# A change to a kernel

A Trainium2 kernel in raw Bass. Each change is traced through the code before it is run; then its result is given, and at the end why.

## The inputs

From the reference program:

~~~python
D_MODEL = 1024
BATCH = 1
SEQ = 128
DEPTH = 1
DEC_BATCH = 1
DEC_SEQ = 512
PAST_LEN = 128
GRID_W = 64
HEAD_DIM = 64
N_HEADS = 12
N_KV_HEADS = 4
GQA_GROUP = N_HEADS // N_KV_HEADS
ATTN_DIM = N_HEADS * HEAD_DIM
KV_DIM = N_KV_HEADS * HEAD_DIM
F_GROUPS = 4
F_HD = 64
F_DIM = F_GROUPS * F_HD
MIX_DIM = F_DIM + ATTN_DIM
IN_DIM = F_DIM + ATTN_DIM + 2 * KV_DIM
WINDOW = 128
Q_BLOCK = 128
ROPE_THETA = 10000.0
N_EXPERTS = 64
TOP_K = 8
N_EXPERT_GROUPS = 8
TOPK_GROUPS = 4
EXPERT_DIM = 256
SHARED_DIM = 256
ROUTED_SCALE = 2.5
MOE_BLOCK = 128
EPS = 1e-6
kernel_name = 'hybrid_fourier_swa_moe_diffusion_step'
_drawn_inputs = setup_inputs
def setup_inputs(seed: int = 0) -> dict:
    key = jax.random.key(seed)
    ks = jax.random.split(key, 24)
    f32 = jnp.float32
    def nrm(k, shape, scale):
        return jax.random.normal(k, shape, f32) * scale
    D = D_MODEL
    return {
        'x_prompt': nrm(ks[0], (BATCH, SEQ, D), 1.0),
        'x_sample': nrm(ks[1], (DEC_BATCH, DEC_SEQ, D), 1.0),
        'cache_k': nrm(ks[2], (DEC_BATCH, DEPTH, PAST_LEN, N_KV_HEADS, HEAD_DIM), 1.0),
        'cache_v': nrm(ks[3], (DEC_BATCH, DEPTH, PAST_LEN, N_KV_HEADS, HEAD_DIM), 1.0),
        'c': nrm(ks[4], (DEC_BATCH, D), 1.0),
        'c_ctx': nrm(ks[5], (D,), 1.0),
        'w_mod': nrm(ks[6], (DEPTH, D, 6 * D), 0.5 * D ** -0.5),
        'b_mod': nrm(ks[7], (DEPTH, 6 * D), 0.02),
        'norm1': 1.0 + nrm(ks[8], (DEPTH, D), 0.05),
        'w_in': nrm(ks[9], (DEPTH, D, IN_DIM), D ** -0.5),
        'w_fourier': nrm(ks[10], (DEPTH, F_GROUPS, F_HD, F_HD), F_HD ** -0.5),
        'sink': nrm(ks[11], (DEPTH, N_HEADS), 0.5),
        'w_out': nrm(ks[12], (DEPTH, MIX_DIM, D), MIX_DIM ** -0.5),
        'norm2': 1.0 + nrm(ks[13], (DEPTH, D), 0.05),
        'w_router': nrm(ks[14], (DEPTH, D, N_EXPERTS), D ** -0.5),
        'router_bias': nrm(ks[15], (DEPTH, N_EXPERTS), 0.01),
        'w_gate': nrm(ks[16], (DEPTH, N_EXPERTS, D, EXPERT_DIM), D ** -0.5),
        'w_up': nrm(ks[17], (DEPTH, N_EXPERTS, D, EXPERT_DIM), D ** -0.5),
        'w_down': nrm(ks[18], (DEPTH, N_EXPERTS, EXPERT_DIM, D), EXPERT_DIM ** -0.5),
        'ws_gate': nrm(ks[19], (DEPTH, D, SHARED_DIM), D ** -0.5),
        'ws_up': nrm(ks[20], (DEPTH, D, SHARED_DIM), D ** -0.5),
        'ws_down': nrm(ks[21], (DEPTH, SHARED_DIM, D), SHARED_DIM ** -0.5),
        'norm_f': 1.0 + nrm(ks[22], (D,), 0.05),
    }
def setup_inputs(seed=0):
    import zlib
    import numpy as np
    out = dict(_drawn_inputs(seed))
    spreads = {}
    factors = {'sink': 8.0}
    for name, (base, spread) in spreads.items():
        noise = np.random.default_rng([zlib.crc32(name.encode()), seed]).standard_normal(out[name].shape)
        drawn = base * np.exp(spread * noise) if base else spread * noise
        out[name] = __import__('jax').numpy.asarray(drawn.astype(out[name].dtype))
    for name, factor in factors.items():
        out[name] = (out[name] * factor).astype(out[name].dtype)
    return out
~~~

## The kernel

This version passes the check below. Parts that the changes do not touch are left out, as marked.

~~~python
from contextlib import ExitStack
import numpy as np
import concourse.bass as bass
from concourse import mybir
F32 = mybir.dt.float32
BF16 = mybir.dt.bfloat16
I32 = mybir.dt.int32
U32 = mybir.dt.uint32
ALU = mybir.AluOpType
ACT = mybir.ActivationFunctionType
AX = mybir.AxisListType.X
P = 128
D = 1024
KD = D // P
LAT = 4
T = 1 + LAT
NTOK = T * P
# ... lines 18 to 22 left out
E = 64
# ... lines 24 to 29 left out
R = 32
# ... lines 31 to 47 left out
TILES = tuple((n, u) for n, r in enumerate(ORDER) for u in range(UNITS[r]))
NQ = len(TILES) // 4
LAST = tuple((FIRST[n] + UNITS[r] - 1) // 4 for n, r in enumerate(ORDER))
XGROUPS = 14
XBLK = 4 * XGROUPS
NT = NQ + XBLK
SLOTS = 5
RBUF = 12
# ... lines 56 to 65 stand in the diff
    keep = np.zeros((P, C_N), np.float32)
    keep[:, C_ID:C_ID + P] = np.eye(P)
# ... lines 68 to 75 left out
    keep[:, C_COL] = a
    keep[:E, C_COL + 1] = key
# ... lines 78 to 83 stand in the diff
            tiles[ORDER[TILES[4 * b + j][0]], j, b] = 1.0
# ... lines 85 to 114 left out
def build(nc, x_prompt, x_sample, cache_k, cache_v, c, c_ctx, w_mod, b_mod, norm1, w_in, w_fourier, sink,
# ... lines 116 to 118 left out
    with ctx:
        def sb(name, shape, dt=F32):
# ... lines 121 to 127 stand in the diff
        xs = sb("xs", [P, T, D])
        reg_h = sb("reg_h", [P, 5120])
        reg_p = sb("reg_p", [P, 7680])
        reg_b = sb("reg_b", [P, 6144])
        reg_y = sb("reg_y", [P, 2560])
        def view(reg, off, *dims):
            n = int(np.prod(dims))
            v = reg[:, off:off + n]
            if len(dims) == 2:
                v = v.rearrange("p (a b) -> p a b", a=dims[0])
            if len(dims) == 3:
                v = v.rearrange("p (a b c) -> p a b c", a=dims[0], b=dims[1])
            return v
# ... lines 141 to 170 left out
        m_cs = view(reg_b, 4864, 2, 2, P)
        g1bc = view(ring, slot(0) + 4096, 2, D)
# ... lines 173 to 178 stand in the diff
        def halves(reg, off, n):
# ... lines 180 to 185 left out
        h2row = view(reg_y, 0, 2, D)
        b_oh = [halves(reg, off, 2 * TOPK * NT).rearrange("p (k v b) -> p k v b", k=TOPK, v=2)
                for reg, off in ((reg_h, 4224), (reg_y, 0))]
# ... lines 189 to 195 stand in the diff
        gm = view(reg_p, 6656, T, E)
        gate_s = view(reg_p, 6976, NQ + 1)
        gate_x = reg_p[:, 6976 + NQ:6976 + NQ + 1]
# ... lines 199 to 205 stand in the diff
        h_t = view(reg_y, 2048, 2, 2 * P)
        keep = sb("keep", [P, C_N])
        ident, ones, iota = keep[:, C_ID:C_ID + P], keep[:, C_ONE:C_ONE + P], keep[:, C_IOTA:C_IOTA + P]
# ... lines 209 to 248 left out
        ecol = view(reg_b, 3904, NT)
        pick = view(reg_b, 4224, 2, E)
# ... lines 251 to 266 left out
        shift = view(reg_b, 4832, E)
# ... lines 268 to 275 stand in the diff
        s_x = sem("tokens_in")
# ... lines 277 to 296 left out
        s_a2 = sem("a2_steps")
# ... lines 298 to 337 left out
        s_x2 = sem("outproj_read")
# ... lines 339 to 345 stand in the diff
        s_r = sem("logits_done")
        s_re = sem("logit_exp_ready")
        s_gm = sem("gates_ready")
        s_gmo = sem("gates_out")
        s_mm = sem("expert_mask_ready")
        s_rt = sem("routing_products_done")
# ... lines 352 to 362 left out
        s_tab = sem("tables_ready")
# ... lines 364 to 368 left out
        s_she = sem("shared_h_t_ready")
        s_shd = sem("shared_down_done")
        s_shm = sem("shared_gated")
        s_shx = sem("shared_added")
# ... lines 373 to 381 stand in the diff
        s_ht = sem("block_h_transposed")
        s_he = sem("block_h_t_ready")
        s_y = sem("block_down_done")
        s_ya = sem("block_y_by_act")
        s_yb = sem("block_y_by_dve")
        s_yo = [sem(f"scattered{i}") for i in range(2)]
        s_gc = sem("block_gates_ready")
        s_rowl = sem("last_token_row_in")
        s_du = sem("second_rows_summed_by_dve")
        s_zero = sem("zero_rows_out")
        s_kept = sem("kept_block_tokens_ready")
        s_epe = sem("extra_block_steps_by_pe")
        s_eact = sem("extra_block_steps_by_act")
        s_edve = sem("extra_block_steps_by_dve")
# ... lines 396 to 413 left out
        homes = (view(ring, slot(3), SLOT), view(ring, slot(0), SLOT), view(ring, slot(1), SLOT), view(reg_p, 0, SLOT),
                 view(ring, slot(2), SLOT))
# ... lines 416 to 419 left out
        def at_least(eng, s, value):
            if not isinstance(value, int) or value > 0:
                eng.wait_ge(s, value)
        def w_gu(home):
            return home[:, 0:4096].rearrange("p (w k f) -> p k w f", w=2, k=KD)
        def w_dn(home):
            return home[:, 4096:SLOT].rearrange("p (k n) -> p k n", k=2)
        n_even, n_odd = (NQ + 1) // 2, NQ // 2
# ... lines 428 to 452 left out
        KEPT = NQ - 2
        def scattered(b):
# ... lines 455 to 462 stand in the diff
        wmod_v = w_mod[0].rearrange("(p k) n -> p k n", p=P)
# ... lines 464 to 467 left out
        def _(sp):
# ... lines 469 to 524 left out
            def load_down(n, e):
                sp.dma_start(homes[n % SLOTS][:, 4096:SLOT], rows_of(wd_v, e)).then_inc(s_dn[n % SLOTS], 16)
# ... lines 527 to 529 left out
            sp.dma_start(ring[:, o + 4096:o + SLOT], ws_down[0].rearrange("(p k) n -> p (k n)", p=P)).then_inc(s_ring[SHARED], 16)
# ... lines 531 to 536 stand in the diff
# ... lines 537 to 542 left out
# ... lines 543 to 549 stand in the diff
                sp.wait_ge(s_g, LAST[n - SLOTS] + 1)
                load_gate_up(n, e[n])
            def next_down(n):
                sp.wait_ge(s_y, LAST[n - SLOTS] + 1)
# ... lines 554 to 565 left out
            groups = sp.value_load(trip[0:1, 0:1], min_val=0, max_val=XGROUPS)
            with sp.If(groups > 0):
                with sp.Fori(0, XGROUPS) as i:
                    with sp.If(i < groups):
# ... lines 570 to 576 stand in the diff
            sp.wait_ge(s_y, KEPT)
            sp.wait_ge(s_yo[0], 16 * (n_even - 1))
            sp.wait_ge(s_yo[1], groups * 64 + 16 * (n_odd - 1))
            sp.wait_ge(s_zero, 32)
# ... lines 581 to 599 left out
        def _(pool):
# ... lines 601 to 622 left out
            for cond in range(2):
                pool.tensor_tensor(a2bc[:, cond, :], a2bc[:, cond, :], n2bc, ALU.mult).then_inc(s_a2, 1)
# ... lines 625 to 717 stand in the diff
# ... lines 718 to 721 left out
            act.dma_start(keep[:], keep_c).then_inc(s_small, 16)
# ... lines 723 to 857 left out
            def shared_silu(t):
# ... lines 859 to 863 left out
                act.copy(up[:, t % 2, :], bank[2 + t % 2][:, F:2 * F])
# ... lines 865 to 875 stand in the diff
                act.copy(h2t[:, t, 0:4, :], bank[4][:, :].rearrange("p (a b) -> p a b", a=4)).then_inc(s_t2a, 1)
            logit_exp(T - 1)
            act.dma_start(nfbc, norm_f.rearrange("(a n) -> a n", a=1).to_broadcast([P, D])).then_inc(s_nf, 16)
            def shared_h_t(t):
                act.wait_ge(s_sht, t + 1)
                if t >= 2:
                    act.wait_ge(s_shd, t - 1)
                act.copy(h_t[:, t % 2, :], bank[4][:, 0:2 * P]).then_inc(s_she, 1)
# ... lines 884 to 890 stand in the diff
# ... lines 891 to 906 left out
# ... lines 907 to 928 stand in the diff
                act.activation(sg[:, p, :], bank[2 + p][:, 0:F], ACT.Silu).then_inc(s_sg, 1)
# ... lines 930 to 952 stand in the diff
            groups = act.value_load(trip[0:1, 0:1], min_val=0, max_val=XGROUPS)
            with act.If(groups > 0):
# ... lines 955 to 974 stand in the diff
            for t in range(T):
                act.wait_ge(s_x3, t + 1)
                act.activation(squared, xs[:, t, :], ACT.Square,
                               accum_out=ssq[:, 2 * T + t:2 * T + t + 1]).then_inc(s_ssq, 1)
# ... lines 979 to 982 left out
        def _(dve):
# ... lines 984 to 1183 left out
            for t in range(T):
# ... lines 1185 to 1205 left out
                if t == T - 1:
                    dve.wait_ge(s_h2a, T)
                    dve.tensor_tensor(h2row[:, t % 2, :], h2row[:, t % 2, :], sh2bc[:, cond, :], ALU.add).then_inc(s_h2, 1)
# ... lines 1209 to 1212 left out
            route(T - 2)
# ... lines 1214 to 1220 stand in the diff
# ... lines 1221 to 1224 left out
            dve.wait_ge(s_rt, 2)
# ... lines 1226 to 1229 left out
            link(dve.scalar_tensor_tensor(by_rank[0:E, 2, :], rank, scal[0:E, 0:1], iota[0:E, 0:E], ALU.is_equal, ALU.mult))
            dve.tensor_reduce(rank_e, by_rank[0:E, 2, :], AX, ALU.add).then_inc(s_ecol, 1)
# ... lines 1232 to 1237 stand in the diff
            link(dve.tensor_scalar(xb[:], over_i[:], 0.0, None, ALU.max))
            link(dve.tensor_tensor_scan(xinc[:], ones[:, 0:E], xb[:], float(NQ), ALU.mult, ALU.add))
# ... lines 1240 to 1249 left out
            link(dve.tensor_scalar(code_i, code.rearrange(flat), -BIG, None, ALU.add))
            link(dve.tensor_single_scalar(part_i, code_i, P - 1, ALU.bitwise_and))
# ... lines 1252 to 1259 stand in the diff
                    dve.wait_ge(s_tb, t - 1)
                    dve.wait_ge(s_oh, t - 1)
                    dve.wait_ge(s_ohr, t - 1)
                with nc.allow_low_precision("zeros, ones and tokens under 128 are exact"):
                    dve.tensor_tensor(hit, iota[:, 0:NT].unsqueeze(1).to_broadcast([P, TOPK, NT]),
                                      block_f[:, t, :].unsqueeze(2).to_broadcast([P, TOPK, NT]), ALU.is_equal).then_inc(s_hit, 1)
                    dve.wait_ge(s_hit, t + 1)
                    dve.tensor_scalar(blocks[:, :, 1, :], hit, scal[:, 0:1], None, ALU.mult)
                    dve.tensor_tensor(place, iota.unsqueeze(1).to_broadcast([P, TOPK, P]),
                                      place_f[:, t, :].unsqueeze(2).to_broadcast([P, TOPK, P]), ALU.is_equal).then_inc(s_oh, 1)
            link(dve.tensor_scalar(x_cmp, xinc, scal[:, 4:5], None, ALU.is_le))
            dve.tensor_reduce(x_e, x_cmp, AX, ALU.add).then_inc(s_ecol, 1)
            dve.wait_ge(s_tb, T)
            link(dve.tensor_copy(row_p, bank[6][:, NT:2 * NT]))
# ... lines 1274 to 1288 stand in the diff
                dve.wait_ge(s_shd, t + 1)
                at_least(dve, s_shx, t)
                for hf in range(2):
                    cols = slice(512 * hf, 512 * hf + 512)
                    last = dve.tensor_tensor(sh_tmp[:, cols], bank[SHARED_BANKS[t][hf]][:, :], g2bc[:, min(t, 1), cols], ALU.mult)
# ... lines 1294 to 1306 stand in the diff
                dve.wait_ge(s_gc, cb + 1)
# ... lines 1308 to 1316 stand in the diff
            def gated(b, p):
                dve.wait_ge(s_sg, b + 1)
                at_least(dve, s_ht, b - 1)
                dve.tensor_tensor(hh[:, p, :], sg[:, p, :], bank[2 + p][:, F:2 * F], ALU.mult).then_inc(s_h, 1)
            def y_out(b):
                y_half(b, b % 2, scattered(b), gate_s[:, b:b + 1], y_banks(b)[1])
            def kept_tokens():
# ... lines 1324 to 1329 left out
                for i in range(2):
                    for t in range(T):
# ... lines 1332 to 1355 stand in the diff
            with dve.If(groups > 0):
                with dve.Fori(0, XGROUPS) as i:
# ... lines 1358 to 1372 stand in the diff
            dve.wait_ge(s_nf, 16)
# ... lines 1374 to 1379 left out
            def first_rows(t):
                rows = token_rows(4 * t)
# ... lines 1382 to 1436 left out
        def _(pe):
# ... lines 1438 to 1713 left out
            def gate_up(home, out, x_of, ks=range(KD)):
                w = w_gu(home)
                for k in ks:
                    last = pe.matmul(bank[out][:, :], x_of(k), w[:, k], start=(k == 0), stop=(k == KD - 1))
                return last
            def h_transposes(src):
                v = src.rearrange("p (q j) -> p j q", j=2)
                for j in range(2):
                    last = pe.transpose(bank[4][:, j * P:(j + 1) * P], v[:, j, :], ident)
                return last
# ... lines 1724 to 1730 left out
            def shared_h_t(t):
                pe.wait_ge(s_shh, t + 1)
                at_least(pe, s_she, t)
                h_transposes(sg_up[t]).then_inc(s_sht, 1)
            def shared_down(t):
# ... lines 1736 to 1744 stand in the diff
# ... lines 1745 to 1812 left out
# ... lines 1813 to 1845 stand in the diff
                p = b % 2
                tiles = [n for n, u in TILES[4 * b:4 * b + 4]]
# ... lines 1848 to 1856 stand in the diff
                for hf in range(2):
                    for i in range(2):
                        for j, n in enumerate(tiles):
# ... lines 1860 to 1936 stand in the diff
            pe.wait_ge(s_yb, KEPT + 1)
# ... lines 1938 to 1977 left out
~~~

## The check

Each version is built for the chip and then run in the instruction-level simulator with its race detector on. The run must end, and the outputs must be finite and agree with the reference within bounds. A version can fail by a data race, a semaphore race, a deadlock, NaN or inf, wrong values, a read of memory that it has not written, or a refusal by the build. The simulator fills memory that was never written with NaN and refuses most reads of bytes that still belong to an earlier tile. The race detector takes semaphore waits and drains, with what follows from them, as order. Queue order serves between TensorE's matmuls and transposes, except in the row-tile case below; on another engine it does not order a compute instruction's write after an earlier compute instruction's read, whatever the distance. It also counts as data races, when nothing orders them, two engines on one PSUM bank and 32-partition quadrant, reads included; two matmuls from different row tiles of one tiling mode into one bank and quadrant; and two Pool instructions in which different Q7 cores both read or both write the same 16 partitions, the cores being counted from each operand's start partition. A wait on an engine's compute instruction covers its earlier compute instructions. Most reads of SBUF or PSUM bytes last written under another tensor's name are refused, padding included.

## Change 1, to the kernel above

~~~diff
--- before.py
+++ after.py
@@ -56,10 +56,9 @@
 NROW = NTOK * TOPK
 SLOT = 6144
 LATER = 2 * KD
-ROW = D + E
 BIG = 65536.0
 HIT = 1e30
-C_ID, C_ONE, C_IOTA, C_VT, C_KEY, C_PERM, C_COL, C_N = 0, 128, 256, 384, 392, 456, 520, 525
+C_ID, C_ONE, C_IOTA, C_VT, C_KEY, C_PERM, C_COL, C_N = 0, 128, 256, 384, 392, 456, 520, 526
 D_ROPE, D_DFT, D_C64, D_S64, D_U, D_ML, D_MR, D_N = 0, 512, 768, 896, 1024, 1152, 1280, 1408
 def shape_constants():
     a = np.arange(P)
@@ -78,6 +77,7 @@
     keep[list(ORDER), C_COL + 2] = R * np.array(FIRST)
     keep[list(ORDER), C_COL + 3] = -R * (np.array(FIRST) + np.array([UNITS[r] for r in ORDER]))
     keep[:, C_COL + 4] = a + NQ
+    keep[:, C_COL + 5] = a // R
     tiles = np.zeros((E, 4, NQ), np.float32)
     for b in range(NQ):
         for j in range(4):
@@ -121,7 +121,9 @@
             return ctx.enter_context(nc.sbuf_tensor(name, shape, dt))
         def sem(name):
             return ctx.enter_context(nc.semaphore(name))
-        h2_dram = nc.dram_tensor("h2_rows", (NTOK, ROW), F32, kind="Internal").ap()
+        h2_dram = nc.dram_tensor("h2_rows", (NTOK, D), F32, kind="Internal").ap()
+        h2_quarters = h2_dram.rearrange("t (g q) -> (t g) q", g=4)
+        gates_dram = nc.dram_tensor("gate_rows", (NTOK, E), F32, kind="Internal").ap()
         y_dram = nc.dram_tensor("expert_rows", (NROW, D), F32, kind="Internal").ap()
         mod_dram = nc.dram_tensor("mod_rows", (6, 2, D), F32, kind="Internal").ap()
         ring = sb("ring", [P, 4 * SLOT])
@@ -173,6 +175,7 @@
         a2bc = view(ring, slot(1) + 4096, 2, D)
         sh2bc = view(reg_b, 2048, 2, D)
         n2bc = view(reg_b, 4096, D)
+        h2perm = view(reg_b, 4096, D)
         g2bc = view(reg_b, 0, 2, D)
         nfbc = view(reg_b, 2048, D)
         h2t = view(reg_p, 0, T, KD * P).rearrange("p t (k q) -> p t k q", k=KD)
@@ -189,7 +192,8 @@
         hits = [halves(reg, off, TOPK * NT).rearrange("p (k b) -> p k b", k=TOPK) for reg, off in ((reg_h, 3200), (reg_y, 1024))]
         row_p = view(reg_h, 3712, NT)
         tile_i = view(reg_h, 3840, NT).bitcast(U32)
-        xg = view(reg_h, 0, 2, ROW)
+        xq = view(reg_h, 0, 2, D)
+        xgate = view(reg_h, 2 * D, 2, E)
         xg_t = view(reg_h, 2176, 2, KD * P)
         hh = view(reg_h, 4224, 2, F)
         sg = view(reg_p, 6144, 2, F)
@@ -199,7 +203,8 @@
         yb = view(reg_y, 0, 2, D)
         token_hit = (view(reg_b, 5120, T, P), view(reg_b, 3072, T, P))
         token_at = view(reg_b, 4944, 2, T)
-        xt_x = xg[:, 0, 0:D]
+        xt_x = xq[:, 0, :]
+        quarter_at = view(reg_p, 7168, 4, NT).bitcast(U32)
         zeros = view(reg_b, 5120, D)
         gated_sum = view(reg_h, 0, D)
         squared = view(reg_h, D, D)
@@ -268,8 +273,9 @@
         x_cmp = view(reg_b, 4608, E)
         row_i = sb("row_i", [P, NT], U32)
         tok_i = sb("tok_i", [P, NT], U32)
-        tokc = sb("tokc", [P, 2], U32)
-        rowc = sb("rowc", [P, 2], U32)
+        tok_f = sb("tok_f", [P, NT])
+        tokc = sb("tokc", [P, 5], U32)
+        rowc = sb("rowc", [P, 1], U32)
         bank = [ctx.enter_context(nc.psum_tensor(f"bank{i}", [P, 512], F32)) for i in range(8)]
         s_c = sem("conditions_in")
         s_small = sem("small_inputs_in")
@@ -339,7 +345,8 @@
         s_x2r = sem("x2_ready")
         s_h2a = sem("h2_rows_scaled")
         s_h2 = sem("h2_rows_ready")
-        s_h2o = [sem(f"h2_rows_out{i}") for i in range(2)]
+        s_h2p = sem("h2_rows_in_quarters")
+        s_h2o = sem("h2_rows_out")
         s_t2 = sem("h2_transposed")
         s_t2a = sem("h2t_by_act")
         s_t2b = sem("h2t_by_dve")
@@ -373,9 +380,9 @@
         s_xg = [sem(f"gathered{i}") for i in range(2)]
         s_idx = sem("pool_index_copied")
         s_pool = sem("pool_wait_passed")
-        s_xt = sem("block_transposed")
-        s_xa = sem("block_t_by_act")
-        s_xb = sem("block_t_by_dve")
+        s_tokf = sem("row_tokens_ready")
+        s_rep = sem("row_tokens_spread")
+        s_xb = sem("block_rows_transposed")
         s_g = sem("block_gate_up_done")
         s_sg = sem("block_silu_ready")
         s_h = sem("block_h_ready")
@@ -455,8 +462,6 @@
             return 16 * (b // 2)
         def y_banks(b):
             return (0, 1) if b == KEPT else (5, 6)
-        def xt_banks(b):
-            return (5, 6) if b >= 2 and b % 2 == 0 and b < KEPT else (0, 1)
         wg_v = w_gate.rearrange("l e (p k) f -> (l e) p (k f)", p=P)
         wu_v = w_up.rearrange("l e (p k) f -> (l e) p (k f)", p=P)
         wd_v = w_down.rearrange("l e (p k) n -> (l e) p (k n)", p=P)
@@ -531,6 +536,9 @@
             sp.wait_ge(s_mta, 2 * T)
             for cond in range(2):
                 broadcast(g2bc[:, cond, :], mod_dram[5, cond:cond + 1, :], s_g2)
+            for t in range(T):
+                sp.wait_ge(s_h2p, t + 1)
+                sp.dma_start(h2_dram[t * P:(t + 1) * P, :], h2perm).then_inc(s_h2o, 16)
             sp.wait_ge(s_op, 2 * T)
             sp.wait_ge(s_x2, 2 * T)
             sp.wait_ge(s_h2a, T)
@@ -543,7 +551,7 @@
             load_gate_up(3, e[3])
             sp.wait_ge(s_shg, T)
             load_down(3, e[3])
-            sp.wait_ge(s_xg[0], 16)
+            sp.wait_ge(s_xg[0], 80)
             load_gate_up(4, e[4])
             def next_gate_up(n):
                 e[n] = sp.value_load(eid[0:1, n:n + 1], min_val=0, max_val=E - 1)
@@ -570,7 +578,7 @@
                         for j in range(4):
                             x = sp.value_load(eid[0:1, bass.ds(i * 4 + E + j, 1)], min_val=0, max_val=E - 1)
                             sp.wait_ge(s_y, KEPT)
-                            sp.wait_ge(s_epe, i * 16 + 4 * j + 1)
+                            sp.wait_ge(s_epe, i * 12 + 3 * j + 1)
                             sp.dma_start(homes[4][:, 0:2048], rows_of(wg_v, x)).then_inc(s_xw, 16)
                             sp.dma_start(homes[4][:, 2048:4096], rows_of(wu_v, x)).then_inc(s_xw, 16)
                             sp.dma_start(homes[4][:, 4096:SLOT], rows_of(wd_v, x)).then_inc(s_xw, 16)
@@ -625,93 +633,88 @@
             for cond in range(2):
                 pool.wait_ge(s_a2, cond + 1)
                 pool.tensor_tensor(a2bc[:, cond, :], a2bc[:, cond, :], n2bc, ALU.add).then_inc(s_a2, 1)
+            pool.wait_ge(s_a2, 4)
+            def quarters_first(t):
+                pool.wait_ge(s_h2, t + 1)
+                at_least(pool, s_h2o, 16 * t)
+                pool.tensor_copy(h2perm.rearrange("p (g k i) -> p g k i", g=4, k=KD),
+                                 h2row[:, t % 2, :].rearrange("p (g i k) -> p g k i", g=4, k=KD)).then_inc(s_h2p, 1)
             for t in range(T - 1):
                 pool.wait_ge(s_x2, 2 * t + 2)
                 pool.tensor_tensor(xs[:, t, :], xs[:, t, :], x2_tmp, ALU.add).then_inc(s_x2r, 1)
                 pool.wait_ge(s_h2a, t + 1)
                 pool.tensor_tensor(h2row[:, t % 2, :], h2row[:, t % 2, :], sh2bc[:, min(t, 1), :], ALU.add)\
                     .then_inc(s_h2, 1)
+                quarters_first(t)
+            quarters_first(T - 1)
             for t in range(T):
                 pool.wait_ge(s_shs, t + 1)
                 pool.tensor_tensor(sg_up[t], sg_up[t], up[:, t % 2, :], ALU.mult).then_inc(s_shh, 1)
-            pool.wait_ge(s_tab, 1)
-            for b in range(2):
-                pool.tensor_copy(tokc[:, b:b + 1], tok_i[:, b:b + 1]).then_inc(s_idx, 1)
-            pool.wait_ge(s_h2o[0], 48)
-            pool.wait_ge(s_h2o[1], 32)
+            pool.wait_ge(s_tab, 2)
+            pool.wait_ge(s_h2o, 16 * T)
             pool.wait_ge(s_gmo, 16)
-            def gather(p):
-                pool.indirect_dma_start(out=xg[:, p, :], out_offset=None, in_=h2_dram,
-                                        in_offset=bass.IndirectOffsetOnAxis(ap=tokc[:, p:p + 1], axis=0),
+            def gather(p, quarters, tokens):
+                for j in range(4):
+                    pool.indirect_dma_start(out=xq[:, p, 2 * P * j:2 * P * (j + 1)], out_offset=None, in_=h2_quarters,
+                                            in_offset=bass.IndirectOffsetOnAxis(ap=quarters(j), axis=0),
+                                            bounds_check=4 * NTOK - 1, oob_is_err=False).then_inc(s_xg[p], 16)
+                pool.indirect_dma_start(out=xgate[:, p, :], out_offset=None, in_=gates_dram,
+                                        in_offset=bass.IndirectOffsetOnAxis(ap=tokens, axis=0),
                                         bounds_check=NTOK - 1, oob_is_err=False).then_inc(s_xg[p], 16)
-            def scatter(cb, p, copied, earlier, by_act=None, by_dve=None):
-                at_least(pool, s_yo[p], earlier)
-                pool.sem_inc(s_pool, 1)
-                pool.tensor_copy(rowc[:, p:p + 1], row_i[:, bass.ds(cb, 1)]).then_inc(s_idx, 1)
-                pool.wait_ge(*(by_act or (s_ya, cb + 1)))
-                pool.wait_ge(*(by_dve or (s_yb, cb + 1)))
-                pool.wait_ge(s_idx, copied)
-                pool.sem_inc(s_pool, 1)
-                pool.indirect_dma_start(out=y_dram, out_offset=bass.IndirectOffsetOnAxis(ap=rowc[:, p:p + 1], axis=0),
+            def next_gather(b):
+                if b < NQ:
+                    if b >= 2:
+                        pool.wait_ge(s_xb, b - 1)
+                        pool.wait_ge(s_gc, b - 1)
+                    gather(b % 2, lambda j: quarter_at[:, j, b:b + 1], tok_i[:, b:b + 1])
+            def scatter(p, rows):
+                pool.indirect_dma_start(out=y_dram, out_offset=bass.IndirectOffsetOnAxis(ap=rows, axis=0),
                                         in_=yb[:, p, :], in_offset=None,
                                         bounds_check=NROW - 1, oob_is_err=False).then_inc(s_yo[p], 16)
-            COPIES = 2 * NQ + 1
-            pool.wait_ge(s_idx, 2)
-            gather(0)
-            gather(1)
-            copies = [2]
-            def next_gather(b):
-                if b < NQ:
-                    pool.wait_ge(s_xt, b - 1)
-                    pool.wait_ge(s_gc, b - 1)
-                    pool.tensor_copy(tokc[:, b % 2:b % 2 + 1], tok_i[:, b:b + 1]).then_inc(s_idx, 1)
-                    copies[0] += 1
-                    pool.wait_ge(s_idx, copies[0])
-                    gather(b % 2)
             def next_scatter(b):
-                copies[0] += 1
-                scatter(b, b % 2, copies[0], scattered(b))
-            next_gather(2)
-            next_gather(3)
+                pool.wait_ge(s_ya, b + 1)
+                pool.wait_ge(s_yb, b + 1)
+                scatter(b % 2, row_i[:, b:b + 1])
+            for b in range(3):
+                next_gather(b)
             pool.wait_ge(s_sht, T)
             pool.memset(zeros, 0.0).then_inc(s_idx, 1)
+            pool.wait_ge(s_idx, 1)
             for b in (KEPT, KEPT + 1):
-                pool.tensor_copy(rowc[:, b % 2:b % 2 + 1], row_i[:, b:b + 1]).then_inc(s_idx, 1)
-            copies[0] += 3
-            pool.wait_ge(s_idx, copies[0])
-            for p in range(2):
-                pool.indirect_dma_start(out=y_dram, out_offset=bass.IndirectOffsetOnAxis(ap=rowc[:, p:p + 1], axis=0),
+                pool.indirect_dma_start(out=y_dram, out_offset=bass.IndirectOffsetOnAxis(ap=row_i[:, b:b + 1], axis=0),
                                         in_=zeros, in_offset=None,
                                         bounds_check=NROW - 1, oob_is_err=False).then_inc(s_zero, 16)
-            for b in range(0, NQ, 2):
-                if b == 2:
-                    pool.wait_ge(s_zero, 32)
-                if b:
-                    next_scatter(b - 2)
-                    if b - 1 < KEPT:
-                        next_scatter(b - 1)
+            next_gather(3)
+            pool.wait_ge(s_zero, 32)
+            for b in range(KEPT):
                 next_gather(b + 4)
-                next_gather(b + 5)
+                next_scatter(b)
             pool.wait_ge(s_trip, 1)
             groups = pool.value_load(trip[0:1, 0:1], min_val=0, max_val=XGROUPS)
             with pool.If(groups > 0):
                 with pool.Fori(0, XGROUPS) as i:
                     with pool.If(i < groups):
                         for j in range(4):
-                            b, done = i * 4 + NQ + j, i * 8 + COPIES + 2 * j
-                            pool.wait_ge(s_xt, KEPT + 1)
-                            pool.wait_ge(s_gc, KEPT + 1)
-                            pool.wait_ge(s_epe, i * 16 + 4 * j + 1)
+                            b, done = i * 4 + NQ + j, i * 12 + 1 + 3 * j
+                            pool.wait_ge(s_xb, NQ)
+                            pool.wait_ge(s_gc, NQ)
+                            pool.wait_ge(s_epe, i * 12 + 3 * j + 1)
                             pool.wait_ge(s_edve, i * 16 + 4 * j + 1)
+                            pool.wait_ge(s_yo[1], i * 64 + 16 * (n_odd - 1 + j))
                             pool.sem_inc(s_pool, 1)
-                            pool.tensor_copy(tokc[:, 1:2], tok_i[:, bass.ds(b, 1)]).then_inc(s_idx, 1)
-                            pool.wait_ge(s_idx, done + 1)
+                            pool.tensor_copy(tokc[:, 0:4], quarter_at[:, :, bass.ds(b, 1)].rearrange("p j b -> p (j b)"))\
+                                .then_inc(s_idx, 1)
+                            pool.tensor_copy(tokc[:, 4:5], tok_i[:, bass.ds(b, 1)]).then_inc(s_idx, 1)
+                            pool.tensor_copy(rowc[:], row_i[:, bass.ds(b, 1)]).then_inc(s_idx, 1)
+                            pool.wait_ge(s_idx, done + 3)
                             pool.sem_inc(s_pool, 1)
-                            gather(1)
-                            scatter(b, 1, done + 2, i * 64 + 16 * (n_odd - 1 + j),
-                                    (s_eact, i * 16 + 4 * j + 5), (s_edve, i * 16 + 4 * j + 5))
-            pool.wait_ge(s_xg[0], 16 * n_even)
-            pool.wait_ge(s_xg[1], groups * 64 + 16 * n_odd)
+                            gather(1, lambda q: tokc[:, q:q + 1], tokc[:, 4:5])
+                            pool.wait_ge(s_eact, i * 12 + 3 * j + 4)
+                            pool.wait_ge(s_edve, i * 16 + 4 * j + 5)
+                            pool.sem_inc(s_pool, 1)
+                            scatter(1, rowc[:])
+            pool.wait_ge(s_xg[0], 80 * n_even)
+            pool.wait_ge(s_xg[1], groups * 320 + 80 * n_odd)
         @block.scalar
         def _(act):
             n_chain = [0]
@@ -865,11 +868,9 @@
                 act.activation(sg_up[t], bank[2 + t % 2][:, 0:F], ACT.Silu).then_inc(s_shs, 1)
             for t in range(T):
                 if t >= 2:
-                    act.wait_ge(s_h2o[t % 2], 16 * (t // 2))
+                    act.wait_ge(s_h2p, t - 1)
                     act.wait_ge(s_t2, 2 * (t - 1))
                 norm2_of(t)
-                act.wait_ge(s_h2, t + 1)
-                act.dma_start(h2_dram[t * P:(t + 1) * P, 0:D], h2row[:, t % 2, :]).then_inc(s_h2o[t % 2], 16)
                 if t:
                     logit_exp(t - 1)
                 act.wait_ge(s_t2, 2 * t + 1)
@@ -884,7 +885,7 @@
             shared_silu(0)
             shared_silu(1)
             act.wait_ge(s_gm, T)
-            act.dma_start(h2_dram[:, D:ROW].rearrange("(t p) e -> p t e", t=T), gm).then_inc(s_gmo, 16)
+            act.dma_start(gates_dram.rearrange("(t p) e -> p t e", t=T), gm).then_inc(s_gmo, 16)
             act.wait_ge(s_rt, 4)
             act.copy(eid[:, 0:E], bank[7][0:1, 256:256 + E]).then_inc(s_eid, 1)
             def rows_of(t):
@@ -907,22 +908,17 @@
             shared_silu(4)
             shared_h_t(1)
             shared_h_t(2)
-            def xt_half(b, p, source=bank[0]):
-                act.wait_ge(s_xt, b + 1)
-                act.copy(xg_t[:, p, 0:512], source[:, :]).then_inc(s_xa, 1)
             def h_t_out(cb, p):
                 act.wait_ge(s_ht, cb + 1)
-                act.copy(h_t[:, p, :], bank[4][:, 0:2 * P]).then_inc(s_he, 1)
+                at_least(act, s_y, cb - 1)
+                act.copy(h_t[:, p, :], bank[4][:, 2 * P * p:2 * P * p + 2 * P]).then_inc(s_he, 1)
             def y_half(cb, p, scattered, gate, source=5):
                 act.wait_ge(s_y, cb + 1)
                 at_least(act, s_yo[p], scattered)
                 act.wait_ge(s_gc, cb + 1)
                 act.activation(yb[:, p, 0:512], bank[source][:, :], ACT.Copy, scale=gate).then_inc(s_ya, 1)
-            act.wait_ge(s_tab, 1)
-            xt_half(0, 0)
             shared_h_t(3)
             shared_h_t(4)
-            xt_half(1, 1)
             def silu(b, p):
                 act.wait_ge(s_g, b + 1)
                 at_least(act, s_h, b - 1)
@@ -930,23 +926,14 @@
             def y_out(b):
                 y_half(b, b % 2, scattered(b), gate_s[:, b:b + 1], y_banks(b)[0])
             act.sem_inc(s_eact, 1)
-            for b in range(0, KEPT - 1, 2):
-                if b == 2:
+            silu(0, 0)
+            act.wait_ge(s_shd, T)
+            for b in range(1, KEPT):
+                h_t_out(b - 1, (b - 1) % 2)
+                silu(b, b % 2)
+                if b == 1:
                     act.wait_ge(s_shx, T)
-                if b:
-                    y_out(b - 2)
-                silu(b, 0)
-                if b:
-                    y_out(b - 1)
-                silu(b + 1, 1)
-                h_t_out(b, 0)
-                for n in range(b + 2, b + 4):
-                    xt_half(n, n % 2, bank[xt_banks(n)[0]])
-                h_t_out(b + 1, 1)
-            y_out(KEPT - 3)
-            silu(KEPT - 1, 0)
-            y_out(KEPT - 2)
-            xt_half(KEPT + 1, 0, bank[xt_banks(KEPT + 1)[0]])
+                y_out(b - 1)
             h_t_out(KEPT - 1, 0)
             y_out(KEPT - 1)
             act.wait_ge(s_trip, 1)
@@ -955,20 +942,17 @@
                 with act.Fori(0, XGROUPS) as i:
                     with act.If(i < groups):
                         for j in range(4):
-                            act.wait_ge(s_xt, NQ)
-                            act.wait_ge(s_epe, i * 16 + 4 * j + 2)
-                            act.copy(xt_x[:, 0:512], bank[0][:, :]).then_inc(s_eact, 1)
-                            act.wait_ge(s_epe, i * 16 + 4 * j + 3)
+                            act.wait_ge(s_epe, i * 12 + 3 * j + 2)
                             act.activation(sg[:, 0, :], bank[2][:, 0:F], ACT.Silu).then_inc(s_eact, 1)
-                            act.wait_ge(s_epe, i * 16 + 4 * j + 4)
+                            act.wait_ge(s_epe, i * 12 + 3 * j + 3)
                             act.copy(h_t[:, 0, :], bank[4][:, 0:2 * P]).then_inc(s_eact, 1)
-                            act.wait_ge(s_epe, i * 16 + 4 * j + 5)
+                            act.wait_ge(s_epe, i * 12 + 3 * j + 4)
                             act.wait_ge(s_yo[1], i * 64 + 16 * (n_odd - 1 + j))
                             act.wait_ge(s_edve, i * 16 + 4 * j + 3)
                             act.activation(yb[:, 1, 0:512], bank[5][:, :], ACT.Copy, scale=gate_x).then_inc(s_eact, 1)
             silu(KEPT, 1)
+            h_t_out(KEPT, 1)
             silu(KEPT + 1, 0)
-            h_t_out(KEPT, 1)
             y_half(KEPT, 1, groups * 64 + scattered(KEPT), gate_s[:, KEPT:KEPT + 1], y_banks(KEPT)[0])
             h_t_out(KEPT + 1, 0)
             y_out(KEPT + 1)
@@ -1214,7 +1198,7 @@
             gates(T - 2)
             route(T - 1)
             cnt, cnt_col = bank[1][:, 0:E], bank[7][0:E, 128:129]
-            scal = keep[:, C_COL:C_COL + 5]
+            scal = keep[:, C_COL:C_COL + 6]
             dve.wait_ge(s_rt, 1)
             dve.tensor_scalar(key_col[0:E], cnt_col, float(E), scal[0:E, 1:2], ALU.mult, ALU.add)
             link(dve.scalar_tensor_tensor(key_row, cnt, float(E), keep[:, C_KEY:C_KEY + E], ALU.mult, ALU.add))
@@ -1232,6 +1216,7 @@
             placed = bank[0][:, 0:T * E].rearrange("p (t e) -> p t e", t=T)
             ends = view(reg_b, 4544, E)
             dve.wait_ge(s_rt, 3)
+            dve.wait_ge(s_h2o, 16 * T)
             dve.tensor_copy(ends, bank[5][:, 0:E])
             link(dve.scalar_tensor_tensor(over_i[:], bank[5][:, E:2 * E], P - 1.0, count, ALU.add, ALU.add))
             link(dve.tensor_single_scalar(over_i[:], over_i[:], 7, ALU.arith_shift_right))
@@ -1252,8 +1237,7 @@
             link(dve.tensor_copy(place_f.rearrange(flat), part_i))
             link(dve.tensor_single_scalar(part_i, code_i, 7, ALU.logical_shift_right))
             link(dve.tensor_copy(block_f.rearrange(flat), part_i))
-            dve.wait_ge(s_h2o[0], 48)
-            dve.wait_ge(s_h2o[1], 32)
+            dve.wait_ge(s_h2p, T)
             for t in range(T):
                 place, blocks, hit = a_oh[t % 2], b_oh[t % 2], hits[t % 2]
                 if t >= 2:
@@ -1274,15 +1258,21 @@
             link(dve.scalar_tensor_tensor(row_i[:], bank[6][:, 0:NT], float(NROW), row_p, ALU.add, ALU.add))
             link(dve.tensor_scalar(tile_i, row_i[:], 10, 7, ALU.logical_shift_right, ALU.logical_shift_left))
             link(dve.tensor_single_scalar(tok_i[:], row_i[:], P - 1, ALU.bitwise_and))
+            dve.tensor_tensor(tok_f[:], tok_i[:], tile_i, ALU.add).then_inc(s_tokf, 1)
             dve.tensor_tensor(tok_i[:], tok_i[:], tile_i, ALU.bitwise_or).then_inc(s_tab, 1)
+            dve.wait_ge(s_rep, 1)
+            dve.tensor_scalar(quarter_at[:, :, 0:NQ], bank[6][:, 2 * NT:2 * NT + 4 * NQ].rearrange("p (j b) -> p j b", j=4),
+                              4.0, scal[:, 5:6], ALU.mult, ALU.add).then_inc(s_tab, 1)
             link(dve.tensor_scalar(xall[:], xinc[0:1, E - 1:E], -float(NQ), None, ALU.add))
             link(dve.tensor_scalar(tripf[:], iota[0:1, 0:XGROUPS], 4.0, xall[:], ALU.mult, ALU.is_lt))
             link(dve.tensor_reduce(tripn[:], tripf[:], AX, ALU.add))
             dve.tensor_copy(trip[:], tripn[:])
-            dve.wait_ge(s_rt, 5)
+            dve.wait_ge(s_rt, 6)
             dve.tensor_scalar(eid[:, E:E + XBLK], bank[5][0:1, 0:XBLK], float(E - 1), None, ALU.min).then_inc(s_trip, 1)
             for j in range(4):
                 dve.tensor_copy(ecol[R * j:R * j + R, 0:NQ], bank[7][R * j:R * j + R, j * NQ:(j + 1) * NQ])
+            dve.tensor_scalar(quarter_at[:, :, NQ:NT], bank[7][:, 4 * NQ + XBLK:4 * NQ + 5 * XBLK].rearrange("p (j b) -> p j b", j=4),
+                              4.0, scal[:, 5:6], ALU.mult, ALU.add)
             link(dve.tensor_copy(ecol[:, NQ:NT], bank[7][:, 4 * NQ:4 * NQ + XBLK]))
             dve.wait_ge(s_g2, 32)
             def shared_sum(t):
@@ -1294,13 +1284,13 @@
                 last.then_inc(s_shm, 1)
                 dve.wait_ge(s_shm, t + 1)
                 dve.tensor_tensor(xs[:, t, :], xs[:, t, :], sh_tmp, ALU.add).then_inc(s_shx, 1)
-            def xt_half(b, p, source=bank[1]):
-                dve.wait_ge(s_xt, b + 1)
-                dve.tensor_copy(xg_t[:, p, 512:1024], source[:, :]).then_inc(s_xb, 1)
-            def block_gates(b, p, expert, gate):
-                dve.wait_ge(s_xt, b + 1)
-                dve.scalar_tensor_tensor(pick[:, p, :], iota[:, 0:E], expert, xg[:, p, D:ROW], ALU.is_equal, ALU.mult,
-                                         accum_out=gate).then_inc(s_gc, 1)
+            def x_in(b):
+                p = b % 2
+                dve.wait_ge(s_xg[p], 80 * (b // 2 + 1))
+                at_least(dve, s_g, b - 1)
+                dve.transpose(xg_t[:, p, :], xq[:, p, :]).then_inc(s_xb, 1)
+                dve.scalar_tensor_tensor(pick[:, p, :], iota[:, 0:E], ecol[:, b:b + 1], xgate[:, p, :], ALU.is_equal, ALU.mult,
+                                         accum_out=gate_s[:, b:b + 1]).then_inc(s_gc, 1)
             def y_half(cb, p, scattered, gate, source=6):
                 dve.wait_ge(s_y, cb + 1)
                 at_least(dve, s_yo[p], scattered)
@@ -1308,9 +1298,6 @@
                 dve.tensor_scalar(yb[:, p, 512:1024], bank[source][:, :], gate, None, ALU.mult).then_inc(s_yb, 1)
             shared_sum(0)
             shared_sum(1)
-            def x_in(b):
-                xt_half(b, b % 2, bank[xt_banks(b)[1]])
-                block_gates(b, b % 2, ecol[:, b:b + 1], gate_s[:, b:b + 1])
             x_in(0)
             shared_sum(2)
             x_in(1)
@@ -1332,24 +1319,15 @@
                         last = dve.tensor_scalar(token_hit[i][:, t, :], iota, token_at[:, i, t:t + 1], None, ALU.is_equal)
                 last.then_inc(s_kept, 1)
             dve.sem_inc(s_edve, 1)
-            for b in range(0, KEPT - 1, 2):
+            for b in range(KEPT):
+                gated(b, b % 2)
+                if b < 2:
+                    shared_sum(3 + b)
+                x_in(b + 2)
                 if b == 4:
                     kept_tokens()
-                if b:
-                    y_out(b - 2)
-                gated(b, 0)
-                if b:
+                if b >= 1:
                     y_out(b - 1)
-                gated(b + 1, 1)
-                if b == 0:
-                    shared_sum(3)
-                    shared_sum(4)
-                for n in range(b + 2, b + 4):
-                    x_in(n)
-            y_out(KEPT - 3)
-            gated(KEPT - 1, 0)
-            y_out(KEPT - 2)
-            x_in(KEPT + 1)
             y_out(KEPT - 1)
             dve.wait_ge(s_trip, 1)
             groups = dve.value_load(trip[0:1, 0:1], min_val=0, max_val=XGROUPS)
@@ -1358,15 +1336,15 @@
                     with dve.If(i < groups):
                         for j in range(4):
                             b = i * 4 + NQ + j
-                            dve.wait_ge(s_xt, NQ)
-                            dve.wait_ge(s_epe, i * 16 + 4 * j + 2)
-                            dve.tensor_copy(xt_x[:, 512:1024], bank[1][:, :]).then_inc(s_edve, 1)
-                            dve.wait_ge(s_eact, i * 16 + 4 * j + 1)
-                            dve.scalar_tensor_tensor(pick[:, 1, :], iota[:, 0:E], ecol[:, bass.ds(b, 1)], xg[:, 1, D:ROW],
+                            dve.wait_ge(s_epe, i * 12 + 3 * j + 1)
+                            dve.wait_ge(s_eact, i * 12 + 3 * j + 1)
+                            dve.wait_ge(s_xg[1], i * 320 + 80 * (n_odd + j + 1))
+                            dve.transpose(xt_x, xq[:, 1, :]).then_inc(s_edve, 1)
+                            dve.scalar_tensor_tensor(pick[:, 1, :], iota[:, 0:E], ecol[:, bass.ds(b, 1)], xgate[:, 1, :],
                                                      ALU.is_equal, ALU.mult, accum_out=gate_x).then_inc(s_edve, 1)
-                            dve.wait_ge(s_eact, i * 16 + 4 * j + 3)
+                            dve.wait_ge(s_eact, i * 12 + 3 * j + 2)
                             dve.tensor_tensor(hh[:, 0, :], sg[:, 0, :], bank[2][:, F:2 * F], ALU.mult).then_inc(s_edve, 1)
-                            dve.wait_ge(s_epe, i * 16 + 4 * j + 5)
+                            dve.wait_ge(s_epe, i * 12 + 3 * j + 4)
                             dve.wait_ge(s_yo[1], i * 64 + 16 * (n_odd - 1 + j))
                             dve.wait_ge(s_edve, i * 16 + 4 * j + 3)
                             dve.tensor_scalar(yb[:, 1, 512:1024], bank[6][:, :], gate_x, None, ALU.mult).then_inc(s_edve, 1)
@@ -1736,9 +1714,6 @@
                 pe.wait_ge(s_she, t + 1)
                 if t == 3:
                     pe.wait_ge(s_shm, 3)
-                if t == 4:
-                    pe.wait_ge(s_xa, 2)
-                    pe.wait_ge(s_xb, 2)
                 down(shared, SHARED_BANKS[t], h_t[:, t % 2, :]).then_inc(s_shd, 1)
             def shared_up(t, k0, k1):
                 if t >= 2 and k0 == 0:
@@ -1813,33 +1788,28 @@
             pe.matmul(bank[7][:, 0:4 * NQ], rank_e.to_broadcast([E, P]), tiles[:], start=True, stop=True)
             pe.matmul(bank[7][:, 4 * NQ:4 * NQ + XBLK], x_e.to_broadcast([P, P]), ident[:, 0:XBLK], start=True, stop=True)\
               .then_inc(s_rt, 1)
-            def block_transposes(b, p, gathered, banks=(0, 1)):
-                pe.wait_ge(s_xg[p], gathered)
-                v = xg[:, p, 0:D].rearrange("p (q k) -> p k q", k=KD)
-                for k in range(KD):
-                    last = pe.transpose(bank[banks[k // 4]][:, (k % 4) * P:(k % 4 + 1) * P], v[:, k, :], ident)
-                last.then_inc(s_xt, 1)
-            def x_in(b):
-                if xt_banks(b)[0] == 5:
-                    at_least(pe, s_ya, b - 2)
-                    at_least(pe, s_yb, b - 2)
-                block_transposes(b, b % 2, 16 * (b // 2 + 1), xt_banks(b))
-            def block_h(cb, p):
-                pe.wait_ge(s_h, cb + 1)
-                at_least(pe, s_he, cb)
-                h_transposes(hh[:, p, :]).then_inc(s_ht, 1)
-            def block_gate_up(b):
+            def block_h(b):
+                pe.wait_ge(s_h, b + 1)
+                at_least(pe, s_he, b)
+                v = hh[:, b % 2, :].rearrange("p (c r j) -> p j c r", j=2, r=R)
+                for j in range(2):
+                    for c in range(4):
+                        o = 2 * P * (b % 2) + j * P
+                        last = pe.matmul(bank[4][R * c:R * c + R, o:o + P], v[:, j, c, :], ident, start=True, stop=True)
+                last.then_inc(s_ht, 1)
+            def block_gate_up(b, between=None):
                 p = b % 2
                 tiles = [n for n, u in TILES[4 * b:4 * b + 4]]
-                pe.wait_ge(s_xa, b + 1)
                 pe.wait_ge(s_xb, b + 1)
                 at_least(pe, s_h, b - 1)
                 for n in sorted(set(tiles)):
                     if FIRST[n] >= 4 * b:
                         pe.wait_ge(*gate_up_in(n))
                 for k in range(KD):
+                    if k == KD // 2 and between:
+                        between()
                     for j, n in enumerate(tiles):
-                        last = pe.matmul(bank[2 + p][R * j:R * j + R, :], xg_t[:, p, k * P + R * j:k * P + R * j + R],
+                        last = pe.matmul(bank[2 + p][R * j:R * j + R, :], xg_t[:, p, 8 * R * j + R * k:8 * R * j + R * k + R],
                                          w_gu(homes[n % SLOTS])[:, k], start=(k == 0), stop=(k == KD - 1))
                 last.then_inc(s_g, 1)
             def block_down(b):
@@ -1848,9 +1818,6 @@
                 pe.wait_ge(s_he, b + 1)
                 at_least(pe, s_ya, min(b, KEPT))
                 at_least(pe, s_yb, min(b, KEPT))
-                if (b % 2 == 0 and b < KEPT - 1) or b == KEPT:
-                    pe.wait_ge(s_xa, min(b + 3, NQ))
-                    pe.wait_ge(s_xb, min(b + 3, NQ))
                 for n in sorted(set(tiles)):
                     if FIRST[n] >= 4 * b:
                         pe.wait_ge(*down_in(n))
@@ -1860,77 +1827,68 @@
                             last = pe.matmul(bank[y_banks(b)[hf]][R * j:R * j + R, :], h_t[:, p, i * P + R * j:i * P + R * j + R],
                                              w_dn(homes[n % SLOTS])[:, i, 512 * hf:512 * hf + 512], start=(i == 0), stop=(i == 1))
                 last.then_inc(s_y, 1)
+            pe.wait_ge(s_tokf, 1)
+            for j in range(4):
+                o = 2 * NT + NQ * j
+                for g in range(4):
+                    last = pe.matmul(bank[6][R * g:R * g + R, o:o + NQ], ident[:, R * j:R * j + R], tok_f[:, 0:NQ],
+                                     start=True, stop=True)
+            last.then_inc(s_rep, 1)
+            for j in range(4):
+                o = 4 * NQ + XBLK * (j + 1)
+                for g in range(4):
+                    last = pe.matmul(bank[7][R * g:R * g + R, o:o + XBLK], ident[:, R * j:R * j + R], tok_f[:, NQ:NT],
+                                     start=True, stop=True)
+            last.then_inc(s_rt, 1)
             shared_down(0)
             shared_h_t(2)
             shared_down(1)
             shared_h_t(3)
-            pe.wait_ge(s_tab, 1)
+            pe.wait_ge(s_tab, 2)
             pe.wait_ge(s_trip, 1)
             pe.wait_ge(s_shm, 1)
             shared_down(2)
-            block_transposes(0, 0, 16)
             groups = pe.value_load(trip[0:1, 0:1], min_val=0, max_val=XGROUPS)
             shared_h_t(4)
             pe.sem_inc(s_epe, 1)
             pe.wait_ge(s_shm, 2)
             block_gate_up(0)
-            block_transposes(1, 1, 16)
             shared_down(3)
-            block_gate_up(1)
             shared_down(4)
-            block_h(0, 0)
+            pe.wait_ge(s_she, T)
+            block_gate_up(1, lambda: block_h(0))
             pe.wait_ge(s_shm, 4)
-            x_in(2)
-            block_h(1, 1)
-            pe.wait_ge(s_shm, T)
-            x_in(3)
-            for b in range(2, KEPT - 1, 2):
-                block_down(b - 2)
-                block_gate_up(b)
+            block_down(0)
+            for b in range(2, KEPT):
+                block_gate_up(b, lambda: block_h(b - 1))
                 block_down(b - 1)
-                block_gate_up(b + 1)
-                block_h(b, 0)
-                for n in range(b + 2, b + 4):
-                    x_in(n)
-                block_h(b + 1, 1)
-            block_down(KEPT - 3)
-            block_gate_up(KEPT - 1)
-            block_down(KEPT - 2)
-            pe.wait_ge(s_xa, KEPT + 1)
-            pe.wait_ge(s_xb, KEPT + 1)
-            x_in(KEPT + 1)
-            block_h(KEPT - 1, 0)
+            block_h(KEPT - 1)
             block_down(KEPT - 1)
             with pe.If(groups > 0):
                 with pe.Fori(0, XGROUPS) as i:
                     with pe.If(i < groups):
                         for j in range(4):
                             b = i * 4 + NQ + j
-                            pe.wait_ge(s_xa, NQ)
-                            pe.wait_ge(s_xb, NQ)
-                            pe.wait_ge(s_xg[1], i * 64 + 16 * (n_odd + j + 1))
-                            v = xg[:, 1, 0:D].rearrange("p (q k) -> p k q", k=KD)
-                            for k in range(KD):
-                                last = pe.transpose(bank[k // 4][:, (k % 4) * P:(k % 4 + 1) * P], v[:, k, :], ident)
-                            last.then_inc(s_epe, 1)
-                            pe.wait_ge(s_eact, i * 16 + 4 * j + 2)
                             pe.wait_ge(s_edve, i * 16 + 4 * j + 2)
                             pe.wait_ge(s_xw, i * 192 + 48 * (j + 1))
-                            gate_up(homes[4], 2, lambda k: xt_x[:, k * P:(k + 1) * P]).then_inc(s_epe, 1)
+                            for k in range(KD):
+                                for u in range(4):
+                                    last = pe.matmul(bank[2][R * u:R * u + R, :], xt_x[:, 8 * R * u + R * k:8 * R * u + R * k + R],
+                                                     w_gu(homes[4])[:, k], start=(k == 0), stop=(k == KD - 1))
+                            last.then_inc(s_epe, 1)
                             pe.wait_ge(s_edve, i * 16 + 4 * j + 4)
-                            pe.wait_ge(s_eact, i * 16 + 4 * j + 1)
+                            pe.wait_ge(s_eact, i * 12 + 3 * j + 1)
                             h_transposes(hh[:, 0, :]).then_inc(s_epe, 1)
-                            pe.wait_ge(s_eact, i * 16 + 4 * j + 4)
+                            pe.wait_ge(s_eact, i * 12 + 3 * j + 3)
                             pe.wait_ge(s_ya, KEPT)
                             pe.wait_ge(s_yb, KEPT)
-                            pe.wait_ge(s_eact, i * 16 + 4 * j + 1)
+                            pe.wait_ge(s_eact, i * 12 + 3 * j + 1)
                             pe.wait_ge(s_edve, i * 16 + 4 * j + 1)
                             down(homes[4], (5, 6), h_t[:, 0, :]).then_inc(s_epe, 1)
             block_gate_up(KEPT)
-            block_gate_up(KEPT + 1)
-            block_h(KEPT, 1)
+            block_gate_up(KEPT + 1, lambda: block_h(KEPT))
             block_down(KEPT)
-            block_h(KEPT + 1, 0)
+            block_h(KEPT + 1)
             block_down(KEPT + 1)
             pe.wait_ge(s_kept, 1)
             pe.wait_ge(s_ya, KEPT + 1)
~~~

### Trace

1. Hunks in order.
- Constants: `ROW` goes; `keep` gains column `C_COL + 5` = `a // R`.
- DRAM: `h2_dram` becomes (NTOK, D); new `h2_quarters`, `gates_dram`.
- Views: `h2perm` at reg_b 4096..5120; `xq`, `xgate` replace `xg` in reg_h; `quarter_at` at reg_p 7168; `tok_f`, `tokc`, `rowc`.
- Semaphores: `s_h2p`, single `s_h2o`, `s_tokf`, `s_rep`; `s_xt`, `s_xa` go; `xt_banks` goes.
- SP: stores `h2perm`; `s_xg[0]` 80; `s_epe` steps of 3.
- Pool: `quarters_first`, five-DMA `gather`, new gather and scatter order, extra loop.
- ACT: loses the h2 store and `xt_half`; `h_t_out` reads alternating halves of bank 4; new block loop.
- DVE: `s_h2o` wait before `ends`; `tok_f`, `quarter_at`; `x_in` uses `dve.transpose`; new block loop.
- PE: block transposes go; `block_h` by matmul; token spreading into banks 6 and 7; new order.

2. Sizes. `act.wait_ge(s_rt, 4)` and `y_out(KEPT + 1)` use parity `b % 2`, and `h_t_out(KEPT + 1, 0)` fixes KEPT odd, so NQ is odd. The bank 7 use ends at 4·NQ + 5·56 ≤ 512, so NQ ≤ 58. `quarter_at` needs 7168 + 4·NT ≤ 7680, so NT ≤ 128. Bank 6 needs 2·NT + 4·NQ = 6·NQ + 112 ≤ 512, so NQ ≤ 66. `UNITS` is left out; `hits` at reg_h 3200 to `row_p` 3712 allows 8·NT/2 ≤ 512, consistent with these bounds.

3. Is `h2perm` ordered against its aliases? It covers `n2bc` (4096..5120), `m_cs` (4864..5376), `pick` 4224, `ends` 4544, `x_cmp` 4608, `shift` 4832, `token_at` 4944. `pool.wait_ge(s_a2, 4)` closes the `n2bc` reads. `dve.wait_ge(s_h2o, 16 * T)` stands before `ends`. The readers of `m_cs` are left out; they belong to the mixer, ahead of `s_x2`. The offsets of the earlier DVE routing tensors `key_row` and `by_rank` are left out.

4. `s_h2o` counts. Copy t waits 16·t, store t waits `s_h2p` t+1, so one DMA is in flight at a time and each value has one meaning. For t = 4 the copy waits 64 and the store brings 80 = 16·T. The counts agree.

5. A cycle in the norm phase? SP now blocks on `s_h2p` before `s_op`; Pool's `quarters_first(0)` needs `s_h2` 1, which it produces itself. Pool's `x2r` for t+1 follows the copy of t, which needs store t−1, issued by SP. ACT at t = 2 waits `s_h2p` 1 before rewriting `h2row[0]`; at t = 4 it waits 3. No cycle in the printed lines. `s_h2` 5 comes from DVE after `s_h2a` T, which needs ACT t = 4, after `s_h2p` 3 and so after `s_h2` 3. Could DVE's increment for t = 4 precede Pool's for t = 3, so that value 4 is ambiguous? DVE's tile 4 work lies in left-out lines 1185 to 1205; x2 of tile 4 reuses `x2_tmp`, ordered only behind Pool's `s_x2r` of t = 3, which precedes Pool's `s_h2` add of t = 3. Pool's wait at 4 is new, but ACT held the same wait `s_h2, t + 1` in program order before `norm2_of(4)`, which ordered increment 4 before `s_h2a` 5. That wait is removed with the store. Now increment 4 (Pool, t = 3) and increment 5 (DVE, t = 4) are ordered only if a left-out wait does so. PE presumably waits `s_h2` per tile, and ACT waits `s_t2, 2 * t + 1` at t = 3 before `norm2_of(4)`: that transpose of tile 3 follows `s_h2` 4. This closes it, given a PE wait that is not printed.

6. Token spreading. PE writes bank 6 after `s_tokf`; `tok_f` follows the linked read of `bank[6][:, 0:NT]`, so bank 6 reads are covered. DVE next: `tok_f` reads `tok_i`, and the following instruction `tok_i[:] = tok_i | tile_i` writes `tok_i` with no wait between. The check states that queue order off TensorE does not order a write after an earlier read, whatever the distance. The `tok_f` instruction carries `.then_inc(s_tokf, 1)`, not `link`, and the next line is the write. No DVE wait on `s_tokf` is printed, and the hunk shows the two lines adjacent. This is a write after read on `tok_i` that nothing orders, met on every schedule.

7. Is the `tok_f` instruction legal? Two uint32 SBUF inputs, fp32 output, add. The Trainium skill, "VectorE: DVE Perf Modes", says integer operands are converted to fp32 and exact below 2^24. The passing `ALU.add` lines mix integer and float outputs; a builder check on this form is not visible.

8. Bank 7 spreading. PE writes columns from 4·NQ + 56 after `s_tokf` only. ACT reads `bank[7][0:1, 256:256 + E]` after `s_rt` 4; PE waits at lines 1745 to 1812 are left out, and the fifth `s_rt` matmul already writes bank 7 there. DVE reads now wait `s_rt` 6. DVE's `quarter_at` read of bank 6 comes before `s_tab` 2; `shared_down(0)` and `(1)` run before `pe.wait_ge(s_tab, 2)`, and `SHARED_BANKS` is left out.

9. Gather: five DMAs share `s_xg[p]`, waited at 80·(b//2+1); the next gather on p waits `s_xb` and `s_gc` b−1. For b = 2 it waits 1, after `x_in(0)`. `xq`/`xgate` end at 2176, where `xg_t` begins. Layout: partition 32g+r of quarter j holds token 32j+r, quarter g; the 32×32 transpose gives partition 32g+i, feature 256g + 8i + k, matching row p·8+k of the weights. Values agree.

10. Bank 4. `block_h(b)` waits `s_he` b; `s_he` b is h_t_out(b−1), so no ACT read overlaps. `block_h(0)` follows `s_she` T. `h_t_out` waits `s_y` cb−1 for the `h_t` slot.

11. Main loop cycle? Pool: gather(b+4) waits `s_xb` b+3, that is `x_in(b+2)` in DVE trip b, before scatter(b). DVE trip b+1 does `y_out(b)`; `y_out(b)` needs scatter(b−2), which follows gather(b+2), needing `x_in(b)`, already done. `x_in(b+2)` needs gather(b+2), after scatter(b−3), needing `y_out(b−3)` of trip b−2. No cycle. Start: DVE `shared_sum(3)` needs `s_shd` 4, after `block_gate_up(0)`; `shared_sum(4)` in trip 1 follows `gated(1)`, needing `silu(1)`, after `h_t_out(0)`; available. `block_down(0)` waits `s_shm` 4 only; the banks of shared tile 4 are left out.

12. Extra loop: PE 3, ACT 3, DVE 4 increments per block match 12, 12, 16; `s_idx` base 1 plus 3 per block matches. `xt_x` = `xq[0]` is free after `s_xb` NQ through Pool's wait and the gather.

13. Weighing. Step 6 is a certain unordered write after read on `tok_i`, reached before any block work. A build refusal (step 7, `dve.transpose` on [128, 1024]) or an earlier alias race on `h2perm` is possible but not shown. The forecast is a data race.

Verdict before the run: it fails with a data race (chance of passing: 17 in 100).

### Result

The version passed the check. It also gave the right result on a Trainium2 chip.

## Why change 1 passed

A near version failed with a data race:

~~~text
PsumBankConflict: PSUM bank conflict (core 0): DVE READ(bank7) and the earlier PE WRITE(bank7) both use PSUM bank 7, partitions 0-31, and nothing orders them: the earlier instruction is PE instruction #1103 and engine DVE is only synchronized with PE instructions through #1090.
Prior Instruction I-7245 :  PE Matmult out=[dt.float32@bank7_set+420:[[512, 32], [1, 56]]] in=[dt.float32@tok_f_set+49:[[105, 128], [1, 56]], dt.float32@keep_set+96:[[526, 128], [1, 32]]] start_tensor_calc=True stop_tensor_calc=True tile_size=(128, 32) tile_position=(0, 0) 
Current Instruction I-4894 : DVE TensorCopy out=[dt.float32@reg_b_set+3904:[[6144, 32], [1, 49]]] in=[dt.float32@bank7_set:[[512, 32], [1, 49]]] 
~~~

From that version to this one:

~~~diff
--- before.py
+++ after.py
@@ -1268,9 +1268,8 @@
             link(dve.tensor_reduce(tripn[:], tripf[:], AX, ALU.add))
             dve.tensor_copy(trip[:], tripn[:])
-            dve.wait_ge(s_rt, 5)
+            dve.wait_ge(s_rt, 6)
             dve.tensor_scalar(eid[:, E:E + XBLK], bank[5][0:1, 0:XBLK], float(E - 1), None, ALU.min).then_inc(s_trip, 1)
             for j in range(4):
                 dve.tensor_copy(ecol[R * j:R * j + R, 0:NQ], bank[7][R * j:R * j + R, j * NQ:(j + 1) * NQ])
-            dve.wait_ge(s_rt, 6)
             dve.tensor_scalar(quarter_at[:, :, NQ:NT], bank[7][:, 4 * NQ + XBLK:4 * NQ + 5 * XBLK].rearrange("p (j b) -> p j b", j=4),
                               4.0, scal[:, 5:6], ALU.mult, ALU.add)
@@ -1792,5 +1791,5 @@
             def block_h(b):
                 pe.wait_ge(s_h, b + 1)
-                at_least(pe, s_he, b - 1)
+                at_least(pe, s_he, b)
                 v = hh[:, b % 2, :].rearrange("p (c r j) -> p j c r", j=2, r=R)
                 for j in range(2):
@@ -1857,4 +1856,5 @@
             shared_down(3)
             shared_down(4)
+            pe.wait_ge(s_she, T)
             block_gate_up(1, lambda: block_h(0))
             pe.wait_ge(s_shm, 4)
~~~

The tightest place is PSUM bank 7. The change adds 16 matmuls that spread `tok_f[:, NQ:NT]` to `o = 4 * NQ + XBLK * (j + 1)`, ending in `last.then_inc(s_rt, 1)`, the sixth increment. The message gives NQ = 49 (row 105 = 49 + 56), so offset 420 = 196 + 4·56 is j = 3, in quadrant 0.

The near version kept `dve.wait_ge(s_rt, 5)` ahead of the `ecol` copies and waited for 6 only after them. Value 5 covers the `x_e` matmul, not the spreading. I-4894, the first `ecol` copy (reg_b 3904, bank columns 0 to 48), was therefore unordered against I-7245 (columns 420 to 475). In the kernel before the change, 5 served because those matmuls did not exist.

The columns are disjoint, but the rule goes by bank and 32-partition quadrant. The message states it, and the Trainium skill, "PSUM — Partial Sum Buffer", agrees: a different address in the same bank and quadrant still collides, with an error status and wrong reads. The near version on a chip: not run.

This version has `dve.wait_ge(s_rt, 6)` before every DVE read of bank 7 there. The other two differences, `at_least(pe, s_he, b)` and `pe.wait_ge(s_she, T)`, concern bank 4 and play no part in this message. It still holds the adjacent `tok_f` and `tok_i` lines, and the run reported no race on them.

The trace in hindsight. Step 6 led to the wrong forecast: "This is a write after read on `tok_i` that nothing orders, met on every schedule." Step 13 then called it certain. The two lines are adjacent and no wait is printed, so the reading of the code was right. What was assumed is that the check's sentence on queue order reaches this pair: two consecutive DVE instructions, the second rewriting `tok_i` in place. The run did not flag it, and the printed lines do not say why.

The warning in the Trainium skill, "VectorE: DVE Perf Modes", concerns a read after a write, and `link` closes that case on the line before. The single suspicion deserved "possible", not "certain".

Step 8 did quote the deciding wait, "DVE reads now wait `s_rt` 6", but gave it one line. The bounds of step 2 hold at NQ = 49: 476, 406 and 7588. Its remark that `act.wait_ge(s_rt, 4)` uses the parity `b % 2` is false: that line waits for a fixed count, and the odd NQ follows from `y_out` and `h_t_out` alone.

To carry over. When a change adds matmuls into spare columns of a PSUM bank, check that every other engine's read of that bank and quadrant, old reads included, is ordered against them: either the new matmuls wait for the read, or the read waits for them (here, by the new semaphore count). A read followed by an in-place rewrite on consecutive DVE instructions went unflagged in this run, so such a pair alone does not make a race certain.
